# A change to a kernel

A Trainium2 kernel in raw Bass. Each change is traced through the code before it is run; then its result is given, and at the end why.

## The inputs

From the reference program:

~~~python
D_MODEL = 1024
BATCH = 1
SEQ = 1024
DEPTH = 1
D_MIX = D_MODEL
D_ATTN = D_MIX // 2
D_POOL = D_MIX - D_ATTN
HEAD_DIM = 64
N_Q_HEADS = D_ATTN // HEAD_DIM
N_KV_HEADS = 2
Q_PER_KV = N_Q_HEADS // N_KV_HEADS
D_KV = N_KV_HEADS * HEAD_DIM
WINDOW = 128
BLOCK = 128
N_BUCKETS = 32
MAX_DISTANCE = 128
POOL_WINDOWS = (2, 4, 8, 16)
N_POOL_GROUPS = len(POOL_WINDOWS)
POOL_GROUP = D_POOL // N_POOL_GROUPS
D_IN = 2 * D_ATTN + 2 * D_KV + 2 * D_POOL
EPS = 1e-6
NEG = -1e30
CHUNK = 64
N_PREV_CHUNKS = 8
BAND_CHUNKS = N_PREV_CHUNKS + 1
N_HEADS = 16
D_ATTN_2 = N_HEADS * HEAD_DIM
D_CONV = D_MODEL
CONV_WIDTH = 3
MAX_REL = 256
D_FF = 4 * D_MODEL
N_BRANCHES = 2
NEG_INF = -1e30
_drawn_inputs = setup_inputs
def setup_inputs(seed=0):
    out = dict(first_inputs(seed))
    for name, value in second_inputs(seed + 1).items():
        if name != "x":
            out[name + "_2"] = value
    return out
def setup_inputs(seed=0):
    import zlib
    import numpy as np
    out = dict(_drawn_inputs(seed))
    spreads = {}
    factors = {'attn_sink': 8.0,
     'q_norm_g_2': 8.0,
     'k_norm_g_2': 8.0,
     'rel_bias_2': 3.345,
     'conv_b_2': 7.381,
     'b_gate_2': 8.0}
    for name, (base, spread) in spreads.items():
        noise = np.random.default_rng([zlib.crc32(name.encode()), seed]).standard_normal(out[name].shape)
        drawn = base * np.exp(spread * noise) if base else spread * noise
        out[name] = __import__('jax').numpy.asarray(drawn.astype(out[name].dtype))
    for name, factor in factors.items():
        out[name] = (out[name] * factor).astype(out[name].dtype)
    return out
~~~

## The kernel

This version passes the check below. Parts that the changes do not touch are left out, as marked.

~~~python
import concourse.bass as bass
from concourse import mybir
from contextlib import ExitStack
import numpy as np
P = 128
T = 1024
NT = T // P
D = 1024
KB = D // P
CW = 256
HD = 64
EPS = 1e-6
# ... lines 13 to 18 left out
class Chain:
    def __init__(self, eng, sem, base=0):
        self.eng, self.sem, self.base, self.n = eng, sem, base, 0
# ... lines 22 to 25 left out
    def close(self, count):
        assert self.n == count, (self.n, count)
class Tally:
    def __init__(self, sem):
        self.sem, self.base = sem, 0
    def at(self, n):
        return self.sem, self.base + n
def program(nc, io, out):
    ctx = ExitStack()
    with ctx:
        def sb(stack, name, shape, dt=F32):
            return stack.enter_context(nc.sbuf_tensor(name, shape, dt))
        def sem(name):
            return ctx.enter_context(nc.semaphore(name))
        def dram(name, shape):
            return nc.dram_tensor(name, shape, F32, kind="Internal").ap()
        x1 = dram("x1_tm", (T, D))
        x2 = dram("x2_tm", (T, D))
        u_parts = dram("u_parts", (7 * 2 * D, 512))
        qkv2 = dram("qkv2_tm", (T, 3072))
        feat2 = dram("feat2_fm", (5120, T))
        bcx2, gate2 = feat2[0:3072, :], feat2[3072:5120, :]
        ext1 = dram("ext1", (8, P, 512))
        ext2 = dram("ext2", (16, P, 768))
# ... lines 50 to 60 left out
        ps = ctx.enter_context(nc.psum_tensor("ps", [P, 8, 512], F32))
# ... lines 62 to 68 left out
        W_OUT1 = seg(io["w_out"], 0, 0, 4, wide=2)
        W_V2 = seg(io["w_in_2"], 0, 2048, 2, wide=2)
        W_QK2 = seg(io["w_in_2"], 0, 0, 8, wide=2)
        seg(io["w_in_2"], 0, 2560, 2, wide=2)
        W_BCX2 = seg(io["w_in_2"], 0, 3072, 12)
        W_GATE = seg(io["w_gate_2"], 0, 0, 8)
# ... lines 75 to 122 left out
        def split_weights(pool, first, last, start, used, rolled=True):
# ... lines 124 to 131 left out
            pairs = (last - first) // 2
            if pairs > 1 and rolled:
# ... lines 134 to 136 left out
                first += 2 * pairs
# ... lines 138 to 141 left out
            def _(sp):
                load_weights(sp, start + 2, min(start + count + 2, N_CHUNKS))
            @block.gpsimd
            def _(pool):
                split_weights(pool, start + 1, min(start + count + 1, N_CHUNKS), start, used)
        def three_passes(out_of, lhs_hi, lhs_lo, rhs_hi, rhs_lo, outs, first, final):
            last = None
            for n, (lhs, rhs) in enumerate(((lhs_hi, rhs_hi), (lhs_hi, rhs_lo), (lhs_lo, rhs_hi))):
# ... lines 150 to 155 stand in the diff
        n_added, n_normed, n_turned = (Tally(sem(n)) for n in ("n_added", "n_normed", "n_turned"))
        row_in = [Tally(sem(f"row_in{s}")) for s in range(4)]
        n_hi, n_lo = Tally(sem("n_hi")), Tally(sem("n_lo"))
        mm_fm = sem("mm_fm")
        ev_fm = sem("ev_fm")
        fm_units = [0]
        def fm_unit(pe, n, slot, fb, u, psl, ready=None, freed=None):
            if fb == 0:
                pe.wait_ge(split_done, n + 1)
            pe.wait_ge(ev_fm, u + 1)
# ... lines 166 to 175 left out
        def fm_half(n, fb, psl, h):
# ... lines 177 to 180 left out
                                    lambda _: a_lo[:, k, h * 512:(h + 1) * 512], (0,), k == 0, k == KB - 1)
# ... lines 182 to 195 stand in the diff
                cu = sb(mem, "conv_u", [P, T + 2])
# ... lines 197 to 215 left out
                def _(sp):
                    load_weights(sp, start + 2, W_OUT2 + 3)
                @block.gpsimd
                def _(pool):
                    split_weights(pool, start + 1, W_OUT2 + 2, start, used, rolled=False)
                @block.tensor
                def _(pe):
                    def unit(w, done, ready=None, release=False):
# ... lines 224 to 226 left out
                        for k in range(KB):
                            if ready is not None:
                                pe.wait_ge(n_lo.sem, ready + k + 1)
# ... lines 230 to 235 left out
                        last.then_inc(done, 1)
# ... lines 237 to 242 stand in the diff
                            pe.wait_ge(ev_gate, v + 3)
                        else:
                            pe.wait_ge(ev_fm, u0 + v + 1)
                        unit(GATES + v, mm_fm, lo0 + v if v % 8 == 0 else None, v % 8 == 7)
                    high, low = halved(w_hi[slot_of(W_OUT2)]), halved(w_lo[slot_of(W_OUT2)])
                    pe.wait_ge(split_done, W_OUT2 + 1)
                    pe.wait_ge(ev_fm, u0 + 19)
                    for k in range(KB // 2):
                        pe.wait_ge(n_lo.sem, lo0 + 16 + k + 1)
                        for t in range(opened):
# ... lines 253 to 317 left out
                def _(dve):
# ... lines 319 to 338 left out
                    for v in range(16):
# ... lines 340 to 346 left out
                        dve.wait_ge(mm_fm, u0 + v + 1)
                        if v < 8:
                            nc.vector.tensor_tensor(res[:, v, :], both_banks(v % 4), gt[:, v % slots, :],
                                                    ALU.mult).then_inc(ev_fm, 1)
                        else:
                            if v > 8:
                                dve.wait_ge(added, v - 8)
                            nc.vector.tensor_tensor(tmp, both_banks(v % 4), gt[:, v % slots, :], ALU.mult).then_inc(ev_fm, 1)
                            dve.wait_ge(ev_fm, u0 + v + 5)
                            nc.vector.tensor_tensor(res[:, v - 8, :], res[:, v - 8, :], tmp, ALU.add).then_inc(added, 1)
                        if v == 2:
                            conv(7)
# ... lines 359 to 365 stand in the diff
        tm_chunks = [2]
        tm_stores = [0, 0]
# ... lines 368 to 380 left out
        def wide_first(pe, n, slot, c):
            pe.wait_ge(split_done, n + 1)
            for t in range(NT):
                pe.wait_ge(ev_tm, c * 8 + (2 * t - 6))
# ... lines 385 to 389 left out
        def phase_tm(start, sections, dst, stored):
# ... lines 391 to 393 left out
            c0 = tm_chunks[0]
            tm_chunks[0] += count
            v0 = list(tm_stores)
# ... lines 397 to 403 stand in the diff
                    hst = sb(mem, "head_stat", [P, 6, NT * heads])
                    h_sq, h_root, h_self, h_done = sem("h_sq"), sem("h_root"), sem("h_self"), sem("h_done")
                feed(block, start, count, lambda j: (mm_tm, j * 8 + (c0 * 8 + 8)))
                dst_v = dst.rearrange("(t p) n -> p t n", p=P)
# ... lines 408 to 419 left out
                def _(pe):
                    def chunk(j, q, before, col, normed):
                        wide_first(pe, j * 2 + start, slot_of(start), j * 2 + c0)
                        wide_second(pe, j * 2 + (start + 1), slot_of(start + 1))
                    each_chunk(pe, chunk)
# ... lines 425 to 451 left out
                def _(act):
                    def chunk(j, q, before, col, normed):
                        if normed:
                            act.wait_ge(h_sq, j + 1)
                            nc.scalar.activation(hst[:, 1, :], hst[:, 0, :], ACT.Sqrt, scale=1.0 / HD,
                                                 bias=eps_t[:, :]).then_inc(h_root, 1)
                            act.wait_ge(h_done, j * 2 + 2)
                        else:
                            act.wait_ge(ev_tm, j * (8 * per) + (c0 * 8 + 8 * per + 8))
                        if normed:
                            act.dma_start(dst_v[:, :, bass.ds(col, width)], stage[:, q, :, :]).then_inc(st_tm[q], 16)
                        else:
                            unstored.append((dst_v[:, :, col:col + width], stage[:, q, :, :], st_tm[q]))
                    each_chunk(act, chunk)
                    act.wait_ge(st_tm[1], 16 * (tm_stores[1] + 1))
                    act.wait_ge(*stored)
            def last_store(act):
# ... lines 469 to 472 left out
        x_in = io["x"][0]
        o_mem = ctx.enter_context(ExitStack())
        o_all = sb(o_mem, "o_all", [P, 4, T])
        def phase_first():
# ... lines 477 to 506 left out
            def used(j):
# ... lines 508 to 514 stand in the diff
                v_st = sb(mem, "v_st_1", [P, NT, 2, P], F32R)
                bias = sb(mem, "bias_1", [P, 2, 2, AFTER + 1])
                sink_t = sb(mem, "sink_1", [P, 8])
                with ExitStack() as early:
# ... lines 519 to 526 left out
                with ExitStack() as late:
# ... lines 528 to 545 left out
                valued, o_half, o_done = sem("valued_1"), sem("o_half_1"), sem("o_done_1")
# ... lines 547 to 597 left out
                def _(pool):
                    nc.gpsimd.memset(zero[:, :], 0.0).then_inc(made, 1)
                    nc.gpsimd.memset(eps_t[:, :], EPS).then_inc(made, 1)
                    nc.gpsimd.memset(ident[:, :], 0.0).then_inc(made, 1)
                    pool.wait_ge(made, 3)
                    nc.gpsimd.affine_select(out=ident[:, :], in_=ident[:, :], compare_op=ALU.not_equal, fill=1.0,
                                            base=0, pattern=[[-1, P]], channel_multiplier=1).then_inc(made, 1)
                    pool.wait_ge(made, 4)
                    pool.sem_inc(raw_in, 16)
                    for part in range(4):
                        if part < 3:
                            pool.wait_ge(hi_part, part + 1)
                        else:
                            pool.wait_ge(hi_done, 1)
                        ks = slice(2 * part, 2 * part + 2)
                        nc.gpsimd.tensor_tensor(w_lo[0][:, ks, :], w_raw[:, ks, :], w_hi[0][:, ks, :].bitcast(F32),
                                                ALU.subtract).then_inc(lo_part if part < 3 else split_done, 1)
                    split_weights(pool, 1, 8, 0, used, rolled=False)
                @block.tensor
                def _(pe):
# ... lines 618 to 676 left out
                    def turn(n):
                        p, b, j = place(n)
                        c0, w = columns(b)
                        pe.wait_ge(scaled, n + 1)
                        if n >= 2:
                            pe.wait_ge(ptlo, n - 1)
                        for i in range(w // P):
                            last = nc.tensor.transpose(ps[:, PT_BANK + n % 2, i * P:(i + 1) * P],
                                                       prob[:, n % 3, c0 + i * P:c0 + (i + 1) * P], ident[:, :])
                        last.then_inc(turned, 1)
# ... lines 687 to 835 left out
                @block.vector
# ... lines 837 to 843 stand in the diff
                    nc.vector.memset(e2[:, :], 0.0).then_inc(e_done, 1)
# ... lines 845 to 969 left out
        def phase_mix():
            windows = (2, 4, 8, 16)
# ... lines 972 to 978 stand in the diff
                y_hi = sb(mem, "mix_y_hi", [P, T], F32R)
# ... lines 980 to 989 left out
                prod_p, hi_p, lo_p = sem("mix_prod_p"), sem("mix_hi_p"), sem("mix_lo_p")
# ... lines 991 to 994 left out
                def _(sp):
                    sp.dma_start(inv[:, :, :], io["pool_inv"].partition_broadcast(P)).then_inc(par, 16)
                    sp.dma_start(pw[:, :, :], io["pool_w"].rearrange("g c d -> c g d")).then_inc(par, 16)
                    sp.dma_start(psc[:, :], io["pool_scale"]).then_inc(par, 16)
                    load_weights(sp, W_U1 + 2, W_OUT1 + 3)
                    sp.wait_ge(par, 48)
                @block.gpsimd
                def _(pool):
                    split_weights(pool, W_U1 + 1, W_OUT1 + 2, W_U1, lambda j: (mm_u, 4 * j + 4), rolled=False)
# ... lines 1004 to 1172 left out
            def last_high(act):
                nc.scalar.activation(a_hi[:, 4 + order[3], :], res[:, 4 + order[3], :], ACT.Copy).then_inc(hi_p, 1)
            def last_low(dve):
# ... lines 1176 to 1183 stand in the diff
            RING, T_BANK = 4, 4
# ... lines 1185 to 1191 stand in the diff
                junk = sb(mem, f"junk_{name}", [P, T])
# ... lines 1193 to 1195 left out
                stage = sb(mem, f"stage_{name}", [P, NT, 512]) if post else None
                def S(n):
                    return sem(f"{n}_{name}")
# ... lines 1199 to 1205 stand in the diff
                def both(t):
# ... lines 1207 to 1209 left out
                def _(sp):
                    if post:
                        sp.dma_start(g_post[:, :], post_gain.partition_broadcast(P)).then_inc(gain_in, 16)
                    for t in range(NT):
                        if t == (0 if post else 4):
                            sp.dma_start(g_pre[:, :], gain.partition_broadcast(P)).then_inc(gain_in, 16)
                            load_weights(sp, O + 3, O + 4)
                        if t == 4:
                            sp.wait_ge(*last_row)
                        if t >= 4:
                            x_ready(sp, t - 4)
                        sp.dma_start(res[:, t, :], x_src[t * P:(t + 1) * P, :]).then_inc(row_in[t % 4].sem, 16)
                    load_weights(sp, O + 4, ends + 1)
                @block.gpsimd
                def _(pool):
                    def split(n):
                        pool.wait_ge(raw_in, (n + 1) * 16)
                        pieces(slot_of(n), lambda: pool.wait_ge(hi_done, n + 1))
                    split(O + 2)
                    pool.wait_ge(*n_mm_l.at(NT))
                    split(O + 3)
                    pool.wait_ge(*n_mm_l.at(2 * NT))
                    split(O + 4)
                    if post:
                        for t in range(NT):
                            x_ready(pool, t)
                            pool.wait_ge(posted, t + 1)
                            nc.gpsimd.tensor_tensor(res[:, t, :], res[:, t, :], mt[:, t, :], ALU.add).then_inc(n_added.sem, 1)
                    pool.wait_ge(*n_mm_r.at(NT))
                    split(O + 5)
                    if post:
                        pool.wait_ge(next_a, NT)
                        split(O + 6)
                @block.tensor
                def _(pe):
# ... lines 1245 to 1256 left out
                    def turn(t):
                        pe.wait_ge(*n_normed.at(t + 1))
                        if t < 2:
                            pe.wait_ge(*n_out_l.at(NT))
                        else:
                            pe.wait_ge(n_lo.sem, lo0 + t - 1)
                        for f in range(KB):
                            last = nc.tensor.transpose(ps[:, T_BANK + 2 * (t % 2) + f // 4, (f % 4) * P:(f % 4 + 1) * P],
                                                       mt[:, t, f * P:(f + 1) * P], ident[:, :])
                        last.then_inc(n_turned.sem, 1)
                    def next_half(t, h):
                        if h == 0:
                            if t == 0:
                                pe.wait_ge(split_done, O + 5)
                            pe.wait_ge(n_lo.sem, lo0 + (t + 1 if t < 4 else 7 + t // 6))
                            if t < RING:
                                pe.wait_ge(posted, RING + t + 1)
                        elif t == 0:
# ... lines 1275 to 1280 stand in the diff
                        else:
                            pe.sem_inc(n_mm_l.sem, 1)
                    pe.wait_ge(split_done, O + 2)
                    pe.wait_ge(*last_row)
# ... lines 1285 to 1287 left out
                    for t in range(NT):
                        right(t)
                        if t >= lag:
                            turn(t - lag)
# ... lines 1292 to 1311 left out
                def _(act):
# ... lines 1313 to 1345 left out
                    def high(t):
                        act.wait_ge(*n_turned.at(t + 1))
                        nc.scalar.activation(a_hi[:, :, t * P:(t + 1) * P], both(t), ACT.Copy).then_inc(n_hi.sem, 1)
                    last_high(act)
                    for t in range(NT):
                        left_out(t)
                        if post:
                            act.wait_ge(squared, passed[0])
                            act.sem_inc(n_out_l.sem, 1)
# ... lines 1355 to 1360 left out
                            high(s - lag)
# ... lines 1362 to 1369 stand in the diff
                def _(dve):
# ... lines 1371 to 1436 left out
            for tally, n in ((n_hi, NT), (n_lo, NT), (n_mm_l, 2 * NT), (n_out_l, NT), (n_mm_r, NT), (n_prepared, NT),
# ... lines 1438 to 1444 stand in the diff
            EARLY = 4
            TAIL = 2 * (STEPS + 2)
# ... lines 1447 to 1453 stand in the diff
                q_st = sb(mem, "q_st_2", [P, 2, T], F32R)
# ... lines 1455 to 1462 left out
                stage = sb(mem, "stage_2", [P, 2, 512])
                st = sb(mem, "st_2", [P, 4, 7])
                gains = sb(mem, "gains_2", [P, 1])
                def S(n):
                    return sem(f"{n}_2")
# ... lines 1468 to 1470 left out
                turned_r, hi_r, lo_r = S("turned_r"), S("hi_r"), S("lo_r")
                hi_v = S("hi_v")
                dve_self = S("dve_sel")
                scored, shifted, exped, scaled = S("scored"), S("shifted"), S("exped"), S("scaled")
                turned, hi_p, lo_p = S("turned"), S("hi_p"), S("lo_p")
                valued, o_half, o_done = S("valued"), S("o_hal"), S("o_done")
                mm_h, ev_h = S("mm_h"), S("ev_h")
                st_h = [S("st_h0"), S("st_h1")]
# ... lines 1479 to 1504 left out
                def _(pe):
# ... lines 1506 to 1516 left out
                    def turn(i, m):
                        k0, k1 = window(m % 8)
                        pe.wait_ge(scaled, i * STEPS + (m + 1))
                        pe.wait_ge(lo_p, i * STEPS + (m + 1))
                        for j in range(k1 - k0):
                            last = nc.tensor.transpose(ps[:, PT_BANK + j // 4, (j % 4) * P:(j % 4 + 1) * P],
                                                       prob[:, m % 4, j * P:(j + 1) * P], ident[:, :])
                        last.then_inc(turned, 1)
                    def values(i, m):
# ... lines 1526 to 1535 left out
                        last.then_inc(valued, 1)
                    def round_(head, r):
                        if r == 0:
                            pe.wait_ge(head_in, (head + 1) * 48)
                        pe.wait_ge(lo_r, head * 2 + (r + 1))
# ... lines 1541 to 1544 left out
                    def product(chunk, x, ks, out_index):
                        fb, half = (x // 2) % 2, x % 2
                        slot = slot_of(w_start + (x + EARLY) // 4)
# ... lines 1548 to 1554 stand in the diff
                                                w_lo[slot][:, k, cols],
# ... lines 1556 to 1560 left out
                    def product_part(i, n, h, last):
                        part = 2 * n + h
                        ends = (8 * KB * part // TAIL, 8 * KB * (part + 1) // TAIL) if last else (2 * part, 2 * part + 2)
                        for x in range(ends[0] // KB, (ends[1] - 1) // KB + 1):
                            ks = range(max(ends[0] - x * KB, 0), min(ends[1] - x * KB, KB))
                            product(i * 2 + (w_start + 1 + x // 4), x, ks, i * 8 + (EARLY + x))
# ... lines 1567 to 1590 left out
                def _(act):
# ... lines 1592 to 1600 left out
                    def round_hi(head, slot, r):
                        act.wait_ge(turned_r, head * 2 + (r + 1))
                        cols = slice(r * 512, (r + 1) * 512)
                        nc.scalar.activation(q_st[0:HD, slot, cols], ps[0:HD, T_BANK, :], ACT.Copy,
                                             scale=gains[0:HD, 0:1])
                        for side in (1, 0):
                            last = nc.scalar.activation(k_hi[side * HD:(side + 1) * HD, slot, cols],
                                                        ps[HD:P, T_BANK, :], ACT.Copy, scale=gains[HD:P, 0:1])
                        last.then_inc(hi_r, 1)
                    def v_high(head, slot):
                        act.wait_ge(head_in, (head + 1) * 48)
                        nc.scalar.activation(v_st[:, slot, :, 0:HD], v_raw[:, :, :], ACT.Copy).then_inc(hi_v, 1)
                    def product_out(i, x):
                        act.wait_ge(mm_h, i * 8 + (EARLY + x + 1))
# ... lines 1615 to 1621 stand in the diff
                    for ready in ready_first:
                        act.wait_ge(*ready)
                    load_head(0)
                    for j in range(2):
                        act.dma_start(gains[j * HD:(j + 1) * HD, :], norm_gains[j].rearrange("(d o) -> d o", o=1)).then_inc(const_in, 16)
# ... lines 1627 to 1629 left out
                    for r in range(2):
                        product_out(0, r - EARLY)
                        product_store(0, r - EARLY)
# ... lines 1633 to 1649 left out
                    def body(i, first, last):
                        for n in range(STEPS + 2 if last else STEPS):
# ... lines 1652 to 1681 left out
                            if prepare:
                                head, slot = i * 2 + (hh + 1), (hh + 1) % 2
                                if nn == 0:
                                    act.wait_ge(shifted, i * STEPS + (8 * hh + 1))
# ... lines 1686 to 1690 left out
                                if nn == 7 and not last:
                                    act.wait_ge(lo_r, i * 4 + (2 * hh + 5))
                                    load_head(i * 2 + (hh + 2))
                    pair_loop(act, body)
                    for x in range(8):
                        if tail_step(x) + 1 >= STEPS + 2:
                            product_out(pairs - 1, x)
                        if tail_step(x) + 2 >= STEPS + 2:
# ... lines 1699 to 1705 stand in the diff
                        nc.vector.memset(pt[:, nslot - 1, 0:P].bitcast(F32), 0.0)
# ... lines 1707 to 1748 left out
                    def body(i, first, last):
                        link = Chain(dve, dve_self, i * PER)
                        for n in range(STEPS + 2 if last else STEPS):
# ... lines 1752 to 1770 left out
                            if n % 2 and not (first and n < 2):
# ... lines 1772 to 1776 left out
                                nc.vector.tensor_tensor(out_rows.rearrange("p a n -> p (a n)"), ps[0:HD, O_BANK, 0:256],
                                                        o_tmp[:, :], ALU.add).then_inc(o_done, 1)
# ... lines 1779 to 1783 left out
                                    round_lo(head, slot, nn // 4)
# ... lines 1785 to 1791 stand in the diff
        UP_PLACE_LAST = {"m2": 0, "m4": 1, "m5": 2, "m3": 3, "m1": 2, "m6": 3, "m7": 2}
        a_in, b_in, c_in = sem("mlp_a_in"), sem("mlp_b_in"), sem("mlp_c_in")
        combined, w_high, w_ready = sem("mlp_combined"), sem("mlp_w_high"), sem("mlp_w_ready")
        u_sum, u_hi, u_lo, p_sum, mm_p = sem("mlp_u_sum"), sem("mlp_u_hi"), sem("mlp_u_lo"), sem("mlp_p_sum"), sem("mlp_mm")
# ... lines 1796 to 1799 left out
        def up_raw(p):
            a = raw_b[:, :, :].rearrange("p k (a n) -> p (k a) n", a=2) if p in ("m2", "m4", "m1", "m6") else w_raw[:, :, :]
# ... lines 1802 to 1826 left out
        def turned_sum(p, t):
            return {"m1": raw_c[:, :, t * P:(t + 1) * P], "m7": turned_row(t, 4), "m6": turned_row(t + 4, 0)}[p]
# ... lines 1829 to 1832 left out
        def load_up(sp, i, c):
# ... lines 1834 to 1843 stand in the diff
                junk = sb(mem, "junk_n3", [P, T])
# ... lines 1845 to 1847 left out
                hi0, lo0 = n_hi.base, n_lo.base
# ... lines 1849 to 1860 left out
                def _(sp):
                    for t in range(NT):
                        if t == 4:
                            sp.dma_start(g_pre[:, :], io["norm2_g_2"].partition_broadcast(P)).then_inc(n_gain_in.sem, 16)
                            load_weights(sp, O + 3, O + 4)
                            load_up(sp, 0, 1)
                        if t >= 4:
                            x_ready(sp, t - 4)
                        sp.dma_start(res[:, t, :], x1[t * P:(t + 1) * P, :]).then_inc(row_in[t % 4].sem, 16)
                    sp.wait_ge(split_done, O + 4)
                    load_up(sp, 0, 0)
                    for t in range(NT):
                        sp.wait_ge(*n_added.at(t + 1))
                        if t >= 4:
                            x2_stored(sp, t - 4)
                        sp.dma_start(x2[t * P:(t + 1) * P, :], res[:, t, :]).then_inc(row_in[t % 4].sem, 16)
# ... lines 1877 to 1916 left out
                def _(pe):
# ... lines 1918 to 1926 left out
                    def turn(t):
                        pe.wait_ge(*n_normed.at(t + 1))
                        if t < 2:
                            pe.wait_ge(*n_out_l.at(NT))
                        else:
                            pe.wait_ge(n_lo.sem, lo0 + t - 1)
                        for f in range(KB):
                            last = nc.tensor.transpose(ps[:, T_BANK + 2 * (t % 2) + f // 4, (f % 4) * P:(f % 4 + 1) * P],
# ... lines 1935 to 1946 stand in the diff
                    for t in range(NT):
                        right(t)
                        if t:
                            turn(t - 1)
                    pe.wait_ge(w_ready, 1)
                    pe.wait_ge(n_lo.sem, lo0 + 4)
# ... lines 1953 to 1955 left out
                    last.then_inc(mm_p, 1)
                    turn(NT - 1)
# ... lines 1958 to 2055 left out
        def phase_mlp():
# ... lines 2057 to 2064 left out
            PART_OF = {"m4": C22, "m3": C11, "m5": C21, "m2": C12, "m1": C22, "m6": C12, "m7": C21}
# ... lines 2066 to 2071 left out
            DOWN_ADDS = {"m1": ((0, 0, ALU.add), (1, 1, ALU.add)), "m2": ((1, 0, ALU.add), (1, 1, ALU.subtract)),
# ... lines 2073 to 2079 stand in the diff
                r0, r1, r2 = (raw_b, raw_more[:, 1, :, :]), (raw_c, raw_more[:, 0, :, :]), (halved(w_raw), raw_more[:, 2, :, :])
# ... lines 2081 to 2114 left out
                def _(sp):
                    down_rows = io["w_down_2"].rearrange("(g b i k p) n -> g b i p k n", g=4, b=2, i=2, p=P)
                    def load_down(g, h, i, j):
                        dst, done = {(0, 0): (r2, a_in), (0, 1): (r0, b_in), (1, 0): (r0, b_in), (1, 1): (r1, c_in)}[i, j]
# ... lines 2119 to 2124 left out
                    def store_part(i, p):
# ... lines 2126 to 2134 left out
                        src = quarters(i)[:, PART_OF[p], :].rearrange("p (b n) -> p b n", b=2)
# ... lines 2136 to 2304 left out
                def _(act):
# ... lines 2306 to 2340 left out
                    def body(i):
                        first, last, tile = i == 0, i == GROUPS - 1, quarters(i)
                        if not first:
                            act.wait_ge(combined, i * 5 + 2)
                            act.wait_ge(mm_p, i * 7)
# ... lines 2346 to 2357 left out
                        if not last:
# ... lines 2359 to 2364 stand in the diff
                        copy(i, 2, tile)
                        if first:
                            operand_high("m7", (0, 1))
                            act.wait_ge(combined, 5)
                            act.wait_ge(mm_p, 3)
# ... lines 2370 to 2373 left out
                            act.wait_ge(mm_p, 5)
# ... lines 2375 to 2421 left out
                def _(dve):
# ... lines 2423 to 2523 left out
                    for s in range(ND):
# ... lines 2525 to 2534 left out
                        if s == 4:
# ... lines 2536 to 2560 stand in the diff
        n = abs(r)
# ... lines 2562 to 2581 left out
def kernel(**inputs):
# ... lines 2583 to 2587 left out
    arrays, io = {}, {}
    def give(name, a):
        a = _np.ascontiguousarray(a)
        arrays[f"in_{name}_dram"] = a
        io[name] = nc.dram_tensor(f"in_{name}_dram", a.shape, _mybir.dt.from_np(a.dtype), kind="ExternalInput").ap()
# ... lines 2593 to 2609 left out
~~~

## The check

Each version is built for the chip and then run in the instruction-level simulator with its race detector on. The run must end, and the outputs must be finite and agree with the reference within bounds. A version can fail by a data race, a semaphore race, a deadlock, NaN or inf, wrong values, a read of memory that it has not written, or a refusal by the build. The simulator fills memory that was never written with NaN and refuses most reads of bytes that still belong to an earlier tile.

## Change 1, to the kernel above

~~~diff
--- before.py
+++ after.py
@@ -150,6 +150,27 @@
                 for o in outs:
                     last = nc.tensor.matmul(out_of(o), lhs, rhs(o), start=first and n == 0, stop=final and n == 2)
             return last
+        phase_left = sem("phase_left")
+        turns = [0]
+        def phase_turn():
+            turns[0] += 1
+            everyone = 4 * turns[0]
+            @block.sync
+            def _(sp):
+                sp.drain().then_inc(phase_left, 1)
+                sp.wait_ge(phase_left, everyone)
+            @block.scalar
+            def _(act):
+                act.drain().then_inc(phase_left, 1)
+                act.wait_ge(phase_left, everyone)
+            @block.vector
+            def _(dve):
+                dve.drain().then_inc(phase_left, 1)
+                dve.wait_ge(phase_left, everyone)
+            @block.gpsimd
+            def _(pool):
+                pool.drain().then_inc(phase_left, 1)
+                pool.wait_ge(phase_left, everyone)
         n_stored = Tally(sem("n_stored"))
         n_mm_l, n_out_l, n_mm_r, n_prepared = (Tally(sem(n)) for n in ("n_mm_l", "n_out_l", "n_mm_r", "n_prepared"))
         n_gain_in, n_chain, n_squared, n_rooted = (Tally(sem(n)) for n in ("n_gain_in", "n_chain", "n_squared", "n_rooted"))
@@ -182,14 +203,15 @@
             return last
         def both_banks(q):
             return ps[:, 2 * q:2 * q + 2, :].rearrange("p b n -> p (b n)")
-        def phase_merge(start, feat_stored):
+        def phase_merge(start, feat_stored, banks_read):
             GATES = 6
             u0 = fm_units[0]
             fm_units[0] += 16
             hi0, lo0 = n_hi.base, n_lo.base
             slots = 4
             opened = 6
-            with ExitStack() as mem, nc.Block() as block:
+            with ExitStack() as mem:
+                phase_turn()
                 yconv = sb(mem, "yconv", [P, KB, T])
                 stage = sb(mem, "stage_g", [P, 2, T])
                 cin = [sb(mem, f"conv_in{n}", [P, 2, T]) for n in range(3)]
@@ -237,6 +259,9 @@
                     for w in range(GATES):
                         if w >= 4:
                             pe.wait_ge(ev_gate, w - 3)
+                        else:
+                            for read in banks_read[w]:
+                                pe.wait_ge(*read)
                         unit(w, mm_gate, None, w == GATES - 1)
                     for v in range(16):
                         if v < 4:
@@ -359,7 +384,7 @@
                     low(2, KB - 1)
             n_hi.base += 3 * KB
             n_lo.base += 3 * KB
-            return opened
+            return opened, (ev_fm, u0 + 20)
         mm_tm = sem("mm_tm")
         ev_tm = sem("ev_tm")
         st_tm = [sem(f"st_tm{s}") for s in range(2)]
@@ -397,7 +422,8 @@
             tm_stores[0] += (groups + 1) // 2
             tm_stores[1] += groups // 2
             heads = width // HD
-            with ExitStack() as mem, nc.Block() as block:
+            with ExitStack() as mem:
+                phase_turn()
                 stage = sb(mem, f"stage_tm{start}", [P, 2, NT, width])
                 if any(normed for _, _, normed in sections):
                     square = sb(mem, "head_square", [P, NT * heads, HD])
@@ -508,7 +534,7 @@
                 if j == 0:
                     return kv_mm, NT
                 return mm_g, 4 * j
-            with ExitStack() as mem, nc.Block() as block:
+            with ExitStack() as mem:
                 q_st = sb(mem, "q_st_1", [P, 2, 2, T], F32R)
                 k_hi = sb(mem, "k_hi_1", [P, 2, T], F32R)
                 k_lo = sb(mem, "k_lo_1", [P, 2, T], F32R)
@@ -837,7 +863,7 @@
                 def _(dve):
                     link = Chain(dve, chain)
                     dve.sem_inc(mm_tm, 16)
-                    dve.sem_inc(ev_tm, 24)
+                    dve.sem_inc(ev_tm, 8)
                     dve.sem_inc(st_tm[0], 16)
                     dve.sem_inc(st_tm[1], 16)
                     nc.vector.memset(e1[:, :], NEG).then_inc(e_done, 1)
@@ -972,7 +998,8 @@
             order = (3, 2, 1, 0)
             opened = 6
             P_BANK = 6
-            with ExitStack() as mem, nc.Block() as block:
+            with ExitStack() as mem:
+                phase_turn()
                 u = sb(mem, "mix_u", [P, 2, T + 16])
                 sums = sb(mem, "mix_sums", [P, 2, T + 16])
                 y = sb(mem, "mix_y", [P, T])
@@ -1176,8 +1203,8 @@
                 dve.wait_ge(hi_p, 4)
                 nc.vector.tensor_tensor(a_lo[:, 4 + order[3], :], res[:, 4 + order[3], :],
                                         a_hi[:, 4 + order[3], :].bitcast(F32), ALU.subtract).then_inc(lo_p, 1)
-            return opened, (last_high, last_low, (lo_p, 4))
-        def phase_norm(name, out_start, opened, x_src, gain, post_gain, x_dst, next_dst, next_col, last_high, last_low, last_row):
+            return opened, (last_high, last_low, (lo_p, 4), (prod_p, 4))
+        def phase_norm(name, out_start, opened, x_src, gain, post_gain, x_dst, next_dst, next_col, last_high, last_low, last_row, banks_read):
             O = out_start
             post = post_gain is not None
             ends = O + 7 if post else O + 6
@@ -1185,7 +1212,8 @@
             lag = 2 if post else 1
             stored = n_stored if x_dst is not None else None
             counted = [0, 0]
-            with ExitStack() as mem, nc.Block() as block:
+            with ExitStack() as mem:
+                phase_turn()
                 w_hi[2] = sb(mem, f"w_hi2_{name}", [P, KB, CW], F32R)
                 w_lo[2] = sb(mem, f"w_lo2_{name}", [P, KB, CW], F32R)
                 mt = sb(mem, f"mt_{name}", [P, NT, T])
@@ -1199,7 +1227,7 @@
                 gain_in, chain, squared, rooted = n_gain_in.sem, n_chain.sem, n_squared.sem, n_rooted.sem
                 if post:
                     posted, rooted_x = S("posted"), S("rooted_x")
-                    next_a, next_b, next_out = S("next_a"), S("next_b"), S("next_out")
+                    next_a, next_b = S("next_a"), S("next_b")
                 hi0, lo0 = n_hi.base, n_lo.base
                 def x_ready(eng, t):
                     eng.wait_ge(*row_in[t % 4].at(16 * (t // 4 + 1)))
@@ -1275,6 +1303,7 @@
                             pe.wait_ge(split_done, O + 6)
                         wide_unit(t, t, slot_of(O + 4 + h), h).then_inc(next_b if h else next_a, 1)
                     pe.wait_ge(split_done, O + 1)
+                    pe.wait_ge(*banks_read)
                     for t in range(NT):
                         if t >= opened:
                             wide_unit(t, t, slot_of(O), 0).then_inc(n_mm_l.sem, 1)
@@ -1362,8 +1391,8 @@
                     if post:
                         for t in range(NT):
                             act.wait_ge(next_b, t + 1)
-                            nc.scalar.activation(stage[:, t, :], ps[:, t, :], ACT.Copy).then_inc(next_out, 1)
-                            act.wait_ge(next_out, t + 1)
+                            nc.scalar.activation(stage[:, t, :], ps[:, t, :], ACT.Copy).then_inc(ev_tm, 2)
+                            act.wait_ge(ev_tm, 8 + 2 * (t + 1))
                             act.dma_start(next_dst[t * P:(t + 1) * P, next_col:next_col + 512],
                                           stage[:, t, :]).then_inc(n_stored.sem, 16)
                 @block.vector
@@ -1438,7 +1467,7 @@
                              (n_added, NT), (n_normed, NT), (n_turned, NT), *((r, 32) for r in row_in), (n_stored, 16 * 2 * NT if post else 0)):
                 tally.base += n
             return n_stored.at(0)
-        def phase_attention(pairs, src, q_col, k_col, v_col, back, ext, norm_gains, w_start, dst, last_store, ready_first, ready_rest):
+        def phase_attention(pairs, src, q_col, k_col, v_col, back, ext, norm_gains, w_start, dst, last_store, banks_read, ready_first, ready_rest):
             nslot = back + 2
             wmax = (back + 1) * P
             STEPS = 16
@@ -1447,7 +1476,8 @@
             def tail_step(x):
                 return next(n for n in range(STEPS + 2) if 8 * KB * (2 * n + 2) // TAIL >= KB * (x + 1))
             S_BANK, PT_BANK, O_BANK, G_BANK, T_BANK = 0, 2, 4, 5, 7
-            with ExitStack() as mem, nc.Block() as block:
+            with ExitStack() as mem:
+                phase_turn()
                 sb(mem, "stored_last", [P, NT, 512])
                 qk_raw = sb(mem, "qk_raw_2", [P, NT, 2, HD])
                 v_raw = sb(mem, "v_raw_2", [P, NT, HD])
@@ -1548,7 +1578,10 @@
                         if 0 in ks:
                             if x % 4 == 0:
                                 pe.wait_ge(split_done, chunk + 1)
-                            pe.wait_ge(ev_h, out_index + 1)
+                            if isinstance(out_index, int) and out_index < 2:
+                                pe.wait_ge(*banks_read[out_index])
+                            else:
+                                pe.wait_ge(ev_h, out_index - 1)
                         for k in ks:
                             cols = slice(fb * P, (fb + 1) * P)
                             last = three_passes(lambda _: ps[:, G_BANK + x % 2, :], w_hi[slot][:, k, cols],
@@ -1615,7 +1648,7 @@
                         act.wait_ge(st_h[x % 2], (i * 4 + (EARLY + x) // 2 + 1) * 16)
                         nc.scalar.activation(stage[:, x % 2, :], ps[:, G_BANK + x % 2, :], ACT.Copy).then_inc(ev_h, 1)
                     def product_store(i, x):
-                        act.wait_ge(ev_h, i * 8 + (EARLY + x + 3))
+                        act.wait_ge(ev_h, i * 8 + (EARLY + x + 1))
                         act.dma_start(dst[bass.ds(i * (4 * P) + (EARLY + x) // 2 * P, P), (x % 2) * 512:(x % 2 + 1) * 512],
                                       stage[:, x % 2, :]).then_inc(st_h[x % 2], 16)
                     last_store(act)
@@ -1699,7 +1732,7 @@
                             product_store(pairs - 1, x)
                 @block.vector
                 def _(dve):
-                    for s_, n_ in ((shifted, 1), (lo_p, 1), (o_done, 1), (valued, 1), (lo_r, 1), (ev_h, 2),
+                    for s_, n_ in ((shifted, 1), (lo_p, 1), (o_done, 1), (valued, 1), (lo_r, 1),
                                    (st_h[0], 16), (st_h[1], 16)):
                         dve.sem_inc(s_, n_)
                     for pt in (pt_hi, pt_lo):
@@ -1785,7 +1818,10 @@
                         if not last:
                             link.close(PER)
                     pair_loop(dve, body)
-            return [(st_h[s], 16 * (4 * pairs + EARLY // 2 + 1)) for s in range(2)]
+            products = 8 * pairs + EARLY
+            return ([(st_h[s], 16 * (4 * pairs + EARLY // 2 + 1)) for s in range(2)],
+                    [[(o_done, 8 * pairs + 1), (ev_h, products - 1)], [(ev_h, products), (lo_r, 4 * pairs + 1)],
+                     [(shifted, STEPS * pairs + 1)], [(lo_p, STEPS * pairs + 1)]])
         UP = ("m2", "m4", "m5", "m3", "m1", "m6", "m7")
         UP_SUMS = ("m2", "m5", "m1", "m6", "m7")
         UP_PLACE = {"m2": 0, "m4": 1, "m5": 2, "m3": 3, "m1": 0, "m6": 1, "m7": 2}
@@ -1834,10 +1870,11 @@
             cols = io["w_up_2"][:, i * 512 + c * CW:i * 512 + (c + 1) * CW].rearrange("(k p) n -> p k n", p=P)
             dst = raw_b[:, :, :].rearrange("p k (a n) -> p (k a) n", a=2) if c else w_raw[:, :, :]
             sp.dma_start(dst, cols).then_inc(b_in if c else a_in, 16)
-        def phase_norm_last(opened):
+        def phase_norm_last(opened, banks_read):
             O = W_OUT2
             RING, T_BANK = 4, 4
-            with ExitStack() as mem, nc.Block() as block:
+            with ExitStack() as mem:
+                phase_turn()
                 w_hi[2] = sb(mem, "w_hi2_n3", [P, KB, CW], F32R)
                 w_lo[2] = sb(mem, "w_lo2_n3", [P, KB, CW], F32R)
                 mt = sb(mem, "mt_n3", [P, NT, T])
@@ -1935,12 +1972,14 @@
                                                        mt[:, t, f * P:(f + 1) * P], ident[:, :])
                         last.then_inc(n_turned.sem, 1)
                     pe.wait_ge(split_done, O + 1)
+                    pe.wait_ge(*banks_read)
                     for t in range(NT):
                         if t >= opened:
                             wide_unit(t, t, slot_of(O), 0).then_inc(n_mm_l.sem, 1)
                         else:
                             pe.sem_inc(n_mm_l.sem, 1)
                     pe.wait_ge(split_done, O + 2)
+                    pe.wait_ge(n_lo.sem, lo0)
                     for t in range(NT):
                         wide_unit(t, t, slot_of(O + 1), 1).then_inc(n_mm_l.sem, 1)
                     pe.wait_ge(split_done, O + 3)
@@ -2073,7 +2112,8 @@
                          "m3": ((0, 1, ALU.add), (1, 1, ALU.add)), "m4": ((0, 0, ALU.add), (1, 0, ALU.add)),
                          "m5": ((0, 0, ALU.subtract), (0, 1, ALU.add)), "m6": ((1, 1, ALU.add),), "m7": ((0, 0, ALU.add),)}
             SPLIT_UP = 20
-            with ExitStack() as mem, nc.Block() as block:
+            with ExitStack() as mem:
+                phase_turn()
                 acc = sb(mem, "mlp_acc", [P, 4, T])
                 copied, ev_p = sem("mlp_copied"), sem("mlp_ev")
                 u_done, u_st = sem("mlp_u_done"), sem("mlp_u_st")
@@ -2359,6 +2399,7 @@
                             act.wait_ge(combined, i * 5 + 3)
                             up_high(i, "m1")
                         if first:
+                            act.wait_ge(mm_p, 2)
                             act.wait_ge(combined, 4)
                             up_high(0, "m6")
                             operand_high("m6")
@@ -2536,25 +2577,26 @@
                             part_sums(GROUPS - 1, ("m5", "m2", "m1"), acc)
                         if s == 6:
                             part_sums(GROUPS - 1, ("m6", "m7"), acc)
-        phase_first()
-        opened, last_of_mix = phase_mix()
-        o_mem.close()
-        stored2 = phase_norm("n2", W_OUT1, opened, x_in, io["norm1_g_2"], io["post_norm_g"], x1, qkv2, 2048, *last_of_mix)
-        last_store = phase_tm(W_QK2, [(4, 0, True), (1, 2560, False)], qkv2, stored2)
-        feat_stored = phase_attention(8, qkv2, 0, 1024, 2048, 4, ext2, (io["q_norm_g_2"], io["k_norm_g_2"]), W_BCX2, feat2,
-                        last_store, [(st_tm[0], 16 * tm_stores[0]), (st_tm[1], 16 * (tm_stores[1] + 1))],
-                        [(st_tm[0], 16 * (tm_stores[0] + 1))])
-        opened = phase_merge(W_GATE + 5, feat_stored)
-        u_mem = ctx.enter_context(ExitStack())
-        raw_b = sb(u_mem, "mlp_raw_b", [P, KB // 2, 512])
-        raw_c = sb(u_mem, "mlp_raw_c", [P, KB // 2, 512])
-        phase_norm_last(opened)
-        with ExitStack() as op_mem:
-            op_hi = sb(op_mem, "mlp_op_hi", [P, 3, 4, 512], F32R)
-            op_lo = sb(op_mem, "mlp_op_lo", [P, 3, 4, 512], F32R)
-        part = sb(u_mem, "mlp_part", [P, 3, 4, 512])
-        raw_more = sb(u_mem, "mlp_raw_more", [P, 3, 4, 512])
-        phase_mlp()
+        with nc.Block() as block:
+            phase_first()
+            opened, last_of_mix = phase_mix()
+            o_mem.close()
+            stored2 = phase_norm("n2", W_OUT1, opened, x_in, io["norm1_g_2"], io["post_norm_g"], x1, qkv2, 2048, *last_of_mix)
+            last_store = phase_tm(W_QK2, [(4, 0, True), (1, 2560, False)], qkv2, stored2)
+            feat_stored, banks_read = phase_attention(8, qkv2, 0, 1024, 2048, 4, ext2, (io["q_norm_g_2"], io["k_norm_g_2"]), W_BCX2, feat2,
+                            last_store, [(ev_tm, tm_chunks[0] * 8 + 8 - 2 * (NT - 1 - t)) for t in (5, 6)], [(st_tm[0], 16 * tm_stores[0]), (st_tm[1], 16 * (tm_stores[1] + 1))],
+                            [(st_tm[0], 16 * (tm_stores[0] + 1))])
+            opened, banks_read = phase_merge(W_GATE + 5, feat_stored, banks_read)
+            u_mem = ctx.enter_context(ExitStack())
+            raw_b = sb(u_mem, "mlp_raw_b", [P, KB // 2, 512])
+            raw_c = sb(u_mem, "mlp_raw_c", [P, KB // 2, 512])
+            phase_norm_last(opened, banks_read)
+            with ExitStack() as op_mem:
+                op_hi = sb(op_mem, "mlp_op_hi", [P, 3, 4, 512], F32R)
+                op_lo = sb(op_mem, "mlp_op_lo", [P, 3, 4, 512], F32R)
+            part = sb(u_mem, "mlp_part", [P, 3, 4, 512])
+            raw_more = sb(u_mem, "mlp_raw_more", [P, 3, 4, 512])
+            phase_mlp()
 def t5_onehot():
     picks = np.zeros((32, 257), np.float32)
     for r in range(-128, 129):
~~~

### Trace

1. Hunks in order.
   - `phase_turn` and `phase_left` added: drain, increment and wait on SP, ACT, DVE and Pool. TensorE is absent.
   - Per-phase `nc.Block()` removed; one Block holds every phase.
   - `phase_merge`: `banks_read[w]` waits for gates 0 to 3; returns `(ev_fm, u0 + 20)`.
   - `phase_first`: seed of `ev_tm` 24 becomes 8.
   - `phase_mix` returns `(prod_p, 4)`; `phase_norm` waits on it.
   - `phase_norm`: `next_out` replaced by `ev_tm` increments of 2.
   - `phase_attention`: bank waits for products 0 and 1; `ev_h` seed of 2 removed, thresholds shifted; returns bank lists.
   - `phase_norm_last`: waits on `banks_read` and `n_lo` at `lo0`.
   - `phase_mlp`: ACT waits `mm_p` 2.
   - Calls moved under the Block.

2. Does `block` resolve? Each phase loses its local binding, so `block` is a free name bound by `with nc.Block() as block:` in `program` before any phase runs. `feed(block, ...)` receives the same object. How the builder appends several bodies per engine is not printed.

3. Is `phase_left` a semaphore race? Turn 1 waits for 4, turn 2 for 8. No engine adds its second increment before it has seen 4, and 4 needs one from each engine. A fast engine may raise the value to 5 while a slow one still waits for 4, which still holds. Each threshold has exactly one set of increments that can meet it. The increment sits on a drain, which the Trainium skill names as the standalone form that waits for the engine to go idle. One semaphore is added and `next_out` goes, so the count is level.

4. TensorE may now run ahead, so each phase entry needs bank guards. Norm to tm first. The seed is 8, and `phase_norm` adds 2 for each t, so bank t is copied at 8 + 2(t+1). `wide_first` at c = 2 waits for 16 + 2t - 6 = 10 + 2t: t = 0 gives 10, t = 7 gives 24. These agree. At the next wide chunk, c = 4, it waits for 26 + 2t, which is 24 + 2(t+1). ACT's wait in tm, with per = 2, is 16j + 40 = 24 + 16(j+1). The old seed of 24 is therefore reached with the same later thresholds. ACT's store waits for 8 + 2(t+1) after its own copy, so the DMA reads finished bytes.

5. Tm to attention. Five wide groups take `tm_chunks` from 2 to 12. The waits are 104 - 2(7 - t): t = 5 gives 100, t = 6 gives 102. The last group starts at 24 + 64 = 88, so bank 5 is free at 88 + 12 = 100 and bank 6 at 102. `G_BANK + x % 2` is 5 for x = -4 and 6 for x = -3, matching out_index 0 and 1. Bank 7 (`T_BANK`) is behind `pe.wait_ge(lo_r, head * 2 + (r + 1))`, whose first 1 is DVE's `sem_inc` after its turn. `turn` is behind `lo_p`, seeded likewise. The bodies of the score and value waits are left out; their `shifted` and `o_done` seeds also come after the turn.

6. Does the `ev_h` shift stay even? Formerly seed 2 and wait out_index + 1; now 0 and out_index - 1. out_index 2 needs 1, the copy of product 0; out_index 4 needs 3, product 2. `product_store` goes from +3 to +1: at x = -4 it needs 1. Only TensorE's out_index below 2 skips `ev_h`, and both take the list. In the rolled loop the smallest x is 0, so no small dynamic index occurs; `out_index - 1` is subtraction on a loop expression.

7. Attention to merge. The list's order looks odd: entry 0 names `o_done` (bank 4) and `ev_h` (bank 5), although w = 0 might suggest banks 0 and 1. Unit GATES + v is read by `both_banks(v % 4)`; with GATES = 6, unit 6 uses pair 0, so unit w uses pair (w + 2) % 4 on an unbroken rotation. Then w = 0 is banks 4, 5; w = 1 banks 6, 7; w = 2 banks 0, 1; w = 3 banks 2, 3. The entries match. Unit's own bank line is left out.

   Counts: `o_done` has odd n over 130 steps, 65 less the first, 64, plus seed 1 = 8 × 8 + 1. `ev_h` has 4 + 64 = 68; the last product on bank 5 is number 66, done at 67 = products - 1. `lo_r` is 4 × 8 + 1 = 33; `shifted` and `lo_p` are 129. All are reachable.

8. Merge to last norm. DVE's wait `u0 + v + 5` after its own increment implies an offset of 4, so 16 evacuations end at u0 + 20. The opened units t = 0 to 5 start at u0 + 19, when only v = 15 (banks 6, 7) may be unread. Units 6 and 7 in the next phase wait for u0 + 20. The second K half needs the last low parts: merge adds 24 = 3·KB increments, and the new `lo0` is exactly the count after them. That wait closes the read of `a_lo` that the old barrier covered.

9. The opened matmuls may still run after the other engines turn. Can someone overwrite their weights? In `phase_norm`, whose Pool body is printed, `split(O + 2)` precedes any TensorE wait, while `split(O + 3)` waits for `n_mm_l` at NT. The phase allocates `w_hi[2]` for the third slot, consistent with O + 2 going there; `slot_of` is not printed. The `pe.sem_inc` for opened units can fire early, but reaching NT needs units 6 and 7 to complete, and MATMULs complete in program order, as the TensorE page of the Trainium skill states.

10. Mix to norm. P_BANK is 6, so the opened banks 0 to 5 are separate and units 6, 7 wait for `prod_p` 4, one for each of four groups, parallel to `hi_p` 4 and `lo_p` 4. First to mix: TensorE's opening waits in mix are left out, as is the end of `phase_first`; nothing can be settled there.

11. Last norm to MLP. `up_high(0, "m6")` rewrites place 1, which m4 reads; `mm_p` 2 covers it. `up_high(0, "m1")` rewrites place 0, read by m2, and no printed wait for m2's matmuls stands before it. Is that open? m2's matmuls are issued before `turn(NT - 1)`, and ACT's last `high` presumably waits for that turn, as the printed one in `phase_norm` does. In-order completion then puts m2 first. Could the new wait hang? m4 precedes m6 in `UP`, and its operands do not come from m6. Entry waits of MLP's TensorE are left out.

12. Weighing. Every printed counter agrees at first, middle and last values. The riskiest new access is TensorE's gate matmul into attention's banks, closed by `for read in banks_read[w]`. The remaining doubt lies in the hidden entries to mix and MLP. A pass is forecast; the fallback is a data race in PSUM there.

Verdict before the run: it passes the check (chance of passing: 71 in 100).

### Result

The version passed the check.

## Why change 1 passed

A near version failed with a data race:

~~~text
PsumBankConflict: PSUM bank conflict (core 0): Activation READ(ps) and the earlier PE WRITE(ps) both use PSUM bank 4, partitions 64-95, and nothing orders them: the earlier instruction is PE instruction #6350 and engine Activation is only synchronized with PE instructions through #6331.
Prior Instruction I-9592 :  PE Matmult out=[dt.float32@ps_set+2048:[[4096, 128], [1, 512]]] in=[dt.float32r@a_hi_set+2048:[[8192, 128], [1, 512]], dt.float32r@w_hi1_set+512:[[2048, 128], [1, 128]]] start_tensor_calc=False stop_tensor_calc=False tile_size=(128, 128) tile_position=(0, 0) 
[cut]
~~~

From that version to this one (the hunks that bear on the fault; 16 others are left out):

~~~diff
--- before.py
+++ after.py
@@ -204,5 +204,5 @@
         def both_banks(q):
             return ps[:, 2 * q:2 * q + 2, :].rearrange("p b n -> p (b n)")
-        def phase_merge(start, feat_stored):
+        def phase_merge(start, feat_stored, banks_read):
             GATES = 6
             u0 = fm_units[0]
@@ -260,4 +260,7 @@
                         if w >= 4:
                             pe.wait_ge(ev_gate, w - 3)
+                        else:
+                            for read in banks_read[w]:
+                                pe.wait_ge(*read)
                         unit(w, mm_gate, None, w == GATES - 1)
                     for v in range(16):
@@ -1813,5 +1819,8 @@
                             link.close(PER)
                     pair_loop(dve, body)
-            return [(st_h[s], 16 * (4 * pairs + EARLY // 2 + 1)) for s in range(2)]
+            products = 8 * pairs + EARLY
+            return ([(st_h[s], 16 * (4 * pairs + EARLY // 2 + 1)) for s in range(2)],
+                    [[(o_done, 8 * pairs + 1), (ev_h, products - 1)], [(ev_h, products), (lo_r, 4 * pairs + 1)],
+                     [(shifted, STEPS * pairs + 1)], [(lo_p, STEPS * pairs + 1)]])
         UP = ("m2", "m4", "m5", "m3", "m1", "m6", "m7")
         UP_SUMS = ("m2", "m5", "m1", "m6", "m7")
@@ -2572,12 +2584,12 @@
             stored2 = phase_norm("n2", W_OUT1, opened, x_in, io["norm1_g_2"], io["post_norm_g"], x1, qkv2, 2048, *last_of_mix)
             last_store = phase_tm(W_QK2, [(4, 0, True), (1, 2560, False)], qkv2, stored2)
-            feat_stored = phase_attention(8, qkv2, 0, 1024, 2048, 4, ext2, (io["q_norm_g_2"], io["k_norm_g_2"]), W_BCX2, feat2,
-                            last_store, [(st_tm[0], 16 * tm_stores[0]), (st_tm[1], 16 * (tm_stores[1] + 1))],
+            feat_stored, banks_read = phase_attention(8, qkv2, 0, 1024, 2048, 4, ext2, (io["q_norm_g_2"], io["k_norm_g_2"]), W_BCX2, feat2,
+                            last_store, [(ev_tm, tm_chunks[0] * 8 + 8 - 2 * (NT - 1 - t)) for t in (5, 6)], [(st_tm[0], 16 * tm_stores[0]), (st_tm[1], 16 * (tm_stores[1] + 1))],
                             [(st_tm[0], 16 * (tm_stores[0] + 1))])
-            opened = phase_merge(W_GATE + 5, feat_stored)
+            opened, banks_read = phase_merge(W_GATE + 5, feat_stored, banks_read)
             u_mem = ctx.enter_context(ExitStack())
             raw_b = sb(u_mem, "mlp_raw_b", [P, KB // 2, 512])
             raw_c = sb(u_mem, "mlp_raw_c", [P, KB // 2, 512])
-            phase_norm_last(opened)
+            phase_norm_last(opened, banks_read)
             with ExitStack() as op_mem:
                 op_hi = sb(op_mem, "mlp_op_hi", [P, 3, 4, 512], F32R)
~~~

With one Block and `phase_turn` leaving TensorE out, no barrier at a phase entry holds its matmuls. Each PSUM bank that its first matmuls write needs a wait that covers its last reader. The riskiest place is attention to merge, where the first four gate units could start while attention's outputs are still being read.

The near version shows this. Its PE write goes to `ps_set+2048`; at 512 fp32 per bank that is bank 4, attention's `O_BANK`. The operands, `a_hi` moving and `w_hi1` stationary, fit gate unit w = 0, which takes banks 4 and 5. The Activation read at partitions 64-95 is likely attention's copy of the upper half of `O_BANK`; that line is not printed. DVE's closing add reads `ps[0:HD, O_BANK, 0:256]` and `o_tmp`, then raises `o_done`.

The passing version adds `for read in banks_read[w]` with `pe.wait_ge(*read)`, whose first entry holds `(o_done, 8 * pairs + 1)`, or 65: seed 1 plus 64 outputs. In the original kernel the end of each phase's Block stood there. The rule comes from the message, "nothing orders them"; the Trainium skill's PSUM page likewise makes two engines on one bank and quadrant a collision.

The trace in hindsight. The forecast was right. Step 7 decided it: it derived that w = 0 takes banks 4 and 5, and the near version's message names bank 4. Its counts recompute: 65 for `o_done`, 67 and 68 for `ev_h`, 33 for `lo_r`, 129 for `shifted` and `lo_p`. Steps 4, 5, 6 and 8 recompute too: 10 + 2t, 100 and 102, 1 and 3, u0 + 20, and merge's 24 increments.



Step 7's rotation rests on unit's left-out bank line; step 9 on `slot_of`; step 10 on `prod_p`'s increments; step 11 on a presumed ACT wait. The pass settles, for the simulator, the doubts about the entries to mix and MLP. A chip was not run.

To carry over. When a barrier between phases is replaced by one that leaves out TensorE, list each PSUM bank that the next phase's first matmuls write, and check that a wait covers its last reader in the phase before, at a count reached only after that read.
